# A change to a kernel

A Trainium2 kernel in raw Bass. Each change is traced through the code before it is run; then its result is given, and at the end why.

## The inputs

From the reference program:

~~~python
D_MODEL = 1024
BATCH = 1
SEQ = 512
DEPTH = 1
N_META = 16
D_MIX = 2 * D_MODEL
D_SSD = D_MIX // 2
SSD_HEAD_DIM = 64
SSD_HEADS = D_SSD // SSD_HEAD_DIM
SSD_GROUPS = 2
SSD_HEADS_PER_GROUP = SSD_HEADS // SSD_GROUPS
SSD_STATE = 128
SSD_CONV = 4
SSD_CHUNK = 256
D_XBC = D_SSD + 2 * SSD_GROUPS * SSD_STATE
D_S5 = D_MIX - D_SSD
S5_GROUP_WIDTH = 16
S5_GROUPS = D_S5 // S5_GROUP_WIDTH
S5_STATE = 64
D_FF = 4 * D_MODEL
D_IN_PROJ = D_SSD + D_XBC + SSD_HEADS + D_S5
NORM_EPS = 1e-5
DT_MIN = 0.001
DT_MAX = 0.1
_first_inputs = first_inputs
_narrow_inputs = first_inputs
DEPTH_2 = 2
CTX_LEN = 256
GRID_W = 64
CONV_DIM = 512
CONV_K = 31
NA_HEADS = 8
HEAD_DIM = 64
NA_DIM = NA_HEADS * HEAD_DIM
NA_KH_MAX = 8
NA_KW = 16
ROPE_THETA = 10000.0
FFN_DIM = 2816
FFN_CONV_K = 3
N_BRANCH = 2
EPS = 1e-6
GLU_END = 2 * CONV_DIM
QKV_END = GLU_END + 3 * NA_DIM
IN_DIM = QKV_END + N_BRANCH * D_MODEL
_drawn_inputs = setup_inputs
def setup_inputs(seed=0):
    out = dict(first_inputs(seed))
    for name, value in second_inputs(seed + 1).items():
        if name != "x":
            out[name + "_2"] = value
    return out
def setup_inputs(seed=0):
    import zlib
    import numpy as np
    out = dict(_drawn_inputs(seed))
    spreads = {}
    factors = {'lam_re': 6.675,
     'ctx_2': 2.748,
     'norm1_g_2': 8.0,
     'conv_dw_b_2': 8.0,
     'conv_ln_g_2': 8.0,
     'conv_ln_b_2': 8.0,
     'na_rpb_2': 8.0,
     'norm2_g_2': 6.392,
     'ffn_dw_b_2': 6.896,
     'final_norm_g_2': 2.837}
    for name, (base, spread) in spreads.items():
        noise = np.random.default_rng([zlib.crc32(name.encode()), seed]).standard_normal(out[name].shape)
        drawn = base * np.exp(spread * noise) if base else spread * noise
        out[name] = jnp.asarray(drawn.astype(out[name].dtype))
    for name, factor in factors.items():
        out[name] = (out[name] * factor).astype(out[name].dtype)
    return out
~~~

## The kernel

This version passes the check below. Parts that the changes do not touch are left out, as marked.

~~~python
import itertools
import math
import numpy as np
import concourse.bass as bass
import concourse.mybir as mybir
from concourse.alu_op_type import AluOpType as ALU
F32 = mybir.dt.float32
F32R = mybir.dt.float32r
ACT = mybir.ActivationFunctionType
AX = mybir.AxisListType
P = 128
DM = 1024
NT = DM // P
SEQ, N_META = 512, 16
TM = SEQ + N_META
HALF = TM // 2
SSD_HEADS, HEAD, STATE = 16, 64, 128
XBC_TILES = (DM + 4 * STATE) // P
CHUNK = 128
NCH = 5
FRONT = NCH * CHUNK - TM
S5_G, S5_H, S5_P = 64, 16, 64
LB = 8
# ... lines 24 to 29 left out
CTX = 256
# ... lines 31 to 41 left out
R = 4
CREDIT = 4
U_U, U_DT, U_XBC, U_Z = 0, 8, 9, 21
U_OUT1, U_GLU, U_OUT2, U_FF = 29, 37, 53, 61
N_B1 = U_FF + 4 * 16
N_ADA = 2 * 48
ADA_SSD = 36
# ... lines 49 to 59 left out
    at = 0
# ... lines 61 to 69 left out
NVEC = vec_layout()
CONST = {"ident": 0, "ones": 128, "ones512": 256, "tri": 384, "rot": 512, "cos": 640, "sin": 1152, "keep": 1664}
NCONST = 1664 + NCH * CHUNK
class Steps:
    def __init__(self, sem, names, first=0):
        self.sem, self.names, self.n = sem, names, len(names)
# ... lines 76 to 82 left out
    def past(self, step, i=0, back=0):
        return (i + (self.first + CREDIT - back)) * self.n + self.names.index(step) + 1
def build(nc, A, out, ud, yd, pd):
    base, K = 16640, 1024
    def at(name, shape, offset, dt=F32):
        assert base + offset + int(np.prod(shape[1:])) * 4 <= 229368, name
        return nc.alloc_sbuf_tensor_at(name, shape, dt, offset=base + offset, align_bytes=4)
# ... lines 90 to 97 left out
    whi = at("whi", [P, R, 8, P], 16 * K, F32R)
    wlo = at("wlo", [P, R, 8, P], 32 * K, F32R)
    wada = at("wada", [P, RA, 8, P], 16 * K)
    O_H, O_HC, O_X = 48 * K, 64 * K, 72 * K
    res = at("res", [P, NT, SEQ], O_H)
# ... lines 103 to 110 stand in the diff
    h1 = at("h1", [P, NT, SEQ], O_HH)
    hlo = at("hlo", [P, NT, SEQ], O_HL, F32R)
    O_C = O_HL + 16 * K
    cst = at("cst", [P, NCONST], O_C)
    O_V = O_C + NCONST * 4
    vec = at("vec", [P, NVEC], O_V)
    O_M = O_V + NVEC * 4
# ... lines 118 to 124 stand in the diff
    ps = nc.alloc_psum_tensor("ps", [P, 8, 512], F32)
    ident = cst[:, CONST["ident"]:CONST["ident"] + P]
    ones = cst[:, CONST["ones"]:CONST["ones"] + P]
    ones512 = cst[:, CONST["ones512"]:CONST["ones512"] + P]
    tri = cst[:, CONST["tri"]:CONST["tri"] + P]
# ... lines 130 to 132 left out
    keep = cst[0:16, CONST["keep"]:CONST["keep"] + NCH * CHUNK]
    def col(name, k=0):
        return vec[:, bass.ds(VEC[name][0] + k, 1)]
# ... lines 136 to 147 left out
    s_out = sem("out_landed")
# ... lines 149 to 162 left out
    def ada_worked(eng, u):
        s, rnd = ada_slot(u)
        if u < ADA_RAW:
            eng.wait_ge(lo_done[s], rnd + 1)
        else:
            eng.wait_ge(ada_used, u - ADA_RAW + 1)
    def loop(eng, n, body):
        if n == 1:
            body(0)
# ... lines 172 to 177 stand in the diff
        return ap if T <= 512 else ap.rearrange("p (a b) -> p a b", a=2)
    def split_hi(act, g, i=0, rb=0):
        if g >= N_UNITS or whole(g):
            return
        s, rnd = slot(g, i, rb)
        act.wait_ge(landed[s], (raw_round(g, i, rb) + 1) * 16)
        act.wait_ge(unit_done[s], rnd + 1)
        act.activation(whi[:, s], wraw[:, s], ACT.Copy).then_inc(hi_done[s], 1)
# ... lines 186 to 191 left out
    def pool_units(pool, U, n, per=4):
# ... lines 193 to 196 left out
    def act_units(act, U, n, per=4):
# ... lines 198 to 211 left out
    def pe_unit(pe, g, i, rb, xh, xl, T, nk=8, dual=False, wide=False, c0=0, more=None):
        s, rnd = slot(g, i, rb)
        (here if whole(g) else hi_split)(pe, g, i, rb)
        pe.wait_ge(acc_free[s], rnd + 1)
        def product(w, x, kt, start, stop):
            parts = [(s + R * (kt // 4), 0, T)] if dual else parts_of(s, T, wide)
            for bank, a, b in parts:
                last = pe.matmul(ps[:, bank, 0:b - a], w[:, s, kt], x[:, kt, c0 + a:c0 + b], start=start, stop=stop)
            if more:
                last = second(pe, s, w, more[x is xl], kt, start, stop)
            return last
        if whole(g):
            for kt in range(nk):
                last = product(wraw, xh, kt, kt % 4 == 0 if dual else kt == 0, kt % 4 == 3 if dual else kt == nk - 1)
            last.then_inc(unit_done[s], 1)
            return
        for kt in range(nk):
            product(whi, xh, kt, kt % 4 == 0 if dual else kt == 0, False)
            product(whi, xl, kt, False, False)
        lo_split(pe, g, i, rb)
        for kt in range(nk):
            last = product(wlo, xh, kt, False, kt % 4 == 3 if dual else kt == nk - 1)
        last.then_inc(unit_done[s], 1)
    def second(pe, s, w, part, kt, start, stop):
        return pe.matmul(ps[:, R + s, 0:CTX], w[:, s, kt], part[:, kt], start=start, stop=stop)
    def pe_quad(pe, g, i, rb, xh, xl, T, nk=8, hi=None, lo=None, wide=False, c0=0, more=None, between=None, held=None, early=None):
        tail = nk - 2
        def product(j, w, x, kt, start=False, stop=False):
# ... lines 240 to 266 left out
        for kt in range(tail):
# ... lines 268 to 311 left out
    NS = SC + 32 * K
    nsq = at("nsq", [P, 2, TM], NS)
    nacc = at("nacc", [P, TM], NS + 8 * TM)
    nrs = at("nrs", [P, TM], NS + 12 * TM)
    ntt = at("ntt", [P, 2, TM], NS + 16 * TM)
    nst = at("nst", [P, 2, 5], NS + 24 * TM)
    n_sq, n_acc, n_sum, n_root, n_rec, n_row, n_t, n_hi, n_lo, n_fin = (
# ... lines 319 to 322 left out
    def token_tiles(T):
        return [(j, min(P, T - j * P)) for j in range(-(-T // P))]
    def squares(n):
        return NT * (n - (1 if n > NORM["ssd"] else 0))
# ... lines 327 to 329 left out
            act.wait_ge(n_acc.sem, n_acc.past("acc", squares(n) + kt - 2))
        act.activation(nsq[:, kt % 2, 0:T], src(kt), ACT.Square).then_inc(n_sq.sem, 1)
    def norm_add(dve, n, kt, T):
        a = nacc[:, 0:T]
        dve.wait_ge(n_sq.sem, n_sq.past("sq", squares(n) + kt))
        if kt == 0:
            if n:
                dve.wait_ge(n_sum.sem, n_sum.past("sum", n - 1))
            dve.tensor_copy(a, nsq[:, 0, 0:T]).then_inc(n_acc.sem, 1)
        else:
            dve.drain()
            dve.tensor_tensor(a, a, nsq[:, kt % 2, 0:T], ALU.add).then_inc(n_acc.sem, 1)
    def norm_act(act, n, T, eps, split=True, shift=None, dst=None, sums=6, one=False):
        norm_root_act(act, n, T, eps, sums)
        if T > 512:
            act.wait_ge(n_row.sem, n_row.past("row", n))
            act.activation(flat(nrs[:, 0:T], T), ps[:, 6:8, 0:HALF], ACT.Copy).then_inc(n_root.sem, 1)
# ... lines 347 to 352 stand in the diff
        if T > P:
            ins = act.activation(nst[:, 0, 0:T // P], ps[:, sums, 0:T // P], ACT.Sqrt, bias=col(eps))
        if tail:
            ins = act.activation(nst[0:tail, 0, T // P:T // P + 1], ps[0:tail, 6, T // P:T // P + 1], ACT.Sqrt, bias=col(eps)[0:tail])
        ins.then_inc(n_root.sem, 1)
# ... lines 358 to 364 stand in the diff
        r = norm_row_dve(dve, n, SEQ)
# ... lines 366 to 368 left out
    def raw_lo_dve(dve, n, kt, src, g, hi, lo):
        dve.wait_ge(n_hi.sem, n_hi.past("hi", hi_before[n] + kt))
        dve.scalar_tensor_tensor(lo[:, kt, 0:SEQ], src(kt), g(kt), hi[:, kt, 0:SEQ].bitcast(F32), ALU.mult, ALU.subtract).then_inc(n_lo.sem, 1)
# ... lines 372 to 377 stand in the diff
            last = pe.matmul(ps[0:w, bank, j:j + 1], nacc[:, j * P:j * P + w], ones[:, 0:1], start=True, stop=True)
        last.then_inc(n_sum.sem, 1)
    def norm_rows_pe(pe, n, T):
        pe.wait_ge(n_rec.sem, n_rec.past("rec", n))
        for j, w in token_tiles(T):
            for lo, hi in [(j * P, j * P + w)] if T <= 512 or j != 2 else [(256, 264), (264, 384)]:
                bank, at0 = (7, 0) if T <= 512 else (6, 0) if lo < HALF else (7, HALF)
                last = pe.matmul(ps[:, bank, lo - at0:hi - at0], nst[0:w, 1, j:j + 1].to_broadcast([w, P]),
                                 ident[0:w, lo - j * P:hi - j * P], start=True, stop=True)
        last.then_inc(n_row.sem, 1)
    def norm_dve(dve, n, src, T, gain, split=True, shift=None, dst=None, one=False):
# ... lines 389 to 407 left out
    def norm_in_place_dve(dve, n, src, T, gain):
        r = norm_row_dve(dve, n, T)
        for kt in range(NT):
            dve.scalar_tensor_tensor(src(kt), src(kt), gain(kt), r, ALU.mult, ALU.mult).then_inc(n_fin.sem, 1)
# ... lines 412 to 418 stand in the diff
            dve.scalar_tensor_tensor(t(kt), src(kt), gain(kt), r, ALU.mult, ALU.mult).then_inc(n_t.sem, 1)
        scaled(0)
        for kt in range(NT):
# ... lines 422 to 424 left out
            dve.wait_ge(n_hi.sem, n_hi.past("hi", h0 + kt))
# ... lines 426 to 432 left out
    NORM = {"mix": 0, "ssd": 1, "s5": 2, "mlp": 3, "c0a": 4, "final1": 5, "l0a": 6, "c0b": 7, "l0b": 8,
            "c1a": 9, "l1a": 10, "l1b": 11, "final2": 12}
# ... lines 435 to 443 left out
    g1 = lambda name: (lambda kt: colr(name, 1, kt))
    rsrc = lambda kt: res[:, kt]
    def normed(name):
        return dict(hi=lambda pe, kt: pe.wait_ge(n_hi.sem, n_hi.past("hi", hi_before[NORM[name]] + kt)),
                    lo=lambda pe, kt: pe.wait_ge(n_lo.sem, n_lo.past("lo", lo_before[NORM[name]] + kt)))
# ... lines 449 to 471 left out
        pe_quad(pe, U_U, 0, 0, xhi, xlo, TM, wide=True, **normed("mix"))
        loop_u(U_U + R, 1, TM)
        pe_unit(pe, U_DT, 0, 0, xhi, xlo, TM, wide=True)
# ... lines 475 to 522 left out
        dve.wait_ge(s_dta.sem, s_dta.past("exp"))
# ... lines 524 to 551 left out
    f_c, f_r = steps("ada_turned", "cols"), steps("ada_scalar", "rows", "ada")
# ... lines 553 to 564 left out
    def ada_rows(act, a):
# ... lines 566 to 568 left out
        for part in range(3):
            h = slice(32 * part + 32, 32 * part + 34)
# ... lines 571 to 577 stand in the diff
        act.activation(mod[:, :].rearrange("p l m c -> p (l m c)")[:, 24 * a:24 * a + 24].rearrange("p (a j c) -> p a j c", a=3, j=4),
                       cols, ACT.Copy).then_inc(f_r.sem, 1)
    def ada_turn(pe, a):
        pe.wait_ge(f_r.sem, f_r.past("rows", a))
        pe.wait_ge(f_r.sem, f_r.past("ada", a, 1))
# ... lines 583 to 586 left out
    ADA_END = {1: 3, 3: 4, 4: 5, 6: 6, 7: 7}
    def ada_dve(dve):
        dve.wait_ge(f_r.sem, f_r.past("ada", NT - 1))
# ... lines 590 to 676 left out
        pe.wait_ge(d_sq.sem, d_sq.past("sq", c - 1))
        for kt in range(NT):
# ... lines 679 to 694 left out
                    pe.wait_ge(f_r.sem, f_r.past("ada", c - 3))
# ... lines 696 to 761 left out
        for kt in range(NT):
# ... lines 763 to 796 left out
        last = dve.tensor_tensor(xdt[:, :], ps[:, 0:2].rearrange("p a (h d) -> p (a h) d", d=HEAD),
                                 adt[:, c, 1].unsqueeze(2).to_broadcast([P, 16, HEAD]), ALU.mult)
# ... lines 799 to 855 left out
        for kt in range(NT):
            raw_lo_dve(dve, NORM["ssd"], kt, ysrc, g1("g_ssd"), hhi, hlo)
    ysrc = lambda kt: Y[:, kt]
    def add_pe(pe, U, n, xh, xl, T, nk=8, hi=None, lo=None, more=None):
        pe_quad(pe, U, 0, 0, xh, xl, T, nk, hi=hi, lo=lo, more=more)
        loop(pe, n - 1, lambda i: [pe_unit(pe, U + R + j, i, 1, xh, xl, T, nk, more=more) for j in range(4)])
    def add_unit_dve(dve, g, i, rb, m, dst, T, gate=None, other=None, r=None):
# ... lines 863 to 876 left out
    def add_dve(dve, U, n, dst, T, gate=None, other=None):
        loop(dve, n, lambda i: [add_unit_dve(dve, U + j, i, 1, i * 4 + j, dst, T, gate, other) for j in range(4)])
        dve.drain()
    def add_norm_dve(dve, U, n, dst, T, gate=None):
        for m in range(NT):
# ... lines 882 to 890 stand in the diff
# ... lines 891 to 921 left out
    yk = at("yk", [P, 2, 8, SEQ // 8], Z2 + 20160)
# ... lines 923 to 938 left out
    s_yw = [sem(f"s5_y_written{b}") for b in range(2)]
    s_yr = [sem(f"s5_y_landed{i}") for i in range(NT)]
# ... lines 941 to 944 left out
    f_a, f_g, f_h = steps("s5_head_copied", "bat", "kac"), steps("s5_gelu", "g"), steps("s5_hi", "hi")
# ... lines 946 to 966 left out
        act.activation(m8, q(X1), ACT.Exp, scale=8.0).then_inc(e_pa.sem, 1)
# ... lines 968 to 970 left out
        act.activation(q(CN), q(Q1), ACT.Sin, bias=col("halfpi"), scale=-1.0).then_inc(e_pa.sem, 1)
# ... lines 972 to 1043 left out
        ins = eng.tensor_copy(ej[:, :, pr, LB * LB], e2[:, :, LB, pr])
# ... lines 1045 to 1117 left out
        dve.wait_ge(f_h.sem, f_h.past("hi", i))
# ... lines 1119 to 1135 left out
        pe.wait_ge(f_r.sem, f_r.past("ada", max([a for k, a in ADA_END.items() if k <= i - 3], default=2)))
# ... lines 1137 to 1161 left out
        pe.wait_ge(f_v.sem, f_v.past("sp", i))
# ... lines 1163 to 1223 left out
    def s5_move(act, i):
        act.wait_ge(f_ka.sem, f_ka.past("ka", i))
        for k in range(LB):
            act.dma_start(mt[16 * k:16 * k + 16, i % 2, :, 16 * k:], ka[:, :, 0:LB - k].rearrange("p g k h -> p g (k h)")).then_inc(f_d[i % 2], 16)
# ... lines 1228 to 1233 stand in the diff
        s5_kernel_act(act, 0)
# ... lines 1235 to 1237 left out
        for i in range(NT):
            if i + 1 < NT:
                s5_move(act, i + 1)
# ... lines 1241 to 1248 stand in the diff
            act.activation(yk[:, i % 2].rearrange("p (q g) c -> p g q c", g=2),
# ... lines 1250 to 1269 stand in the diff
        out_done = lambda e, kt: e.wait_ge(acc_free[(U_GLU + 2 * kt) % R], read_out(U_GLU + 2 * kt))
        src = lambda kt: s5o[:, kt]
        for m in range(NT):
# ... lines 1273 to 1277 left out
            act.activation(sgl[:, m % 2], ps[:, s, :], ACT.Sigmoid, bias=col("b_glu", m + 8)).then_inc(acc_free[s], 1)
# ... lines 1279 to 1288 stand in the diff
        n, src = NORM["s5"], lambda kt: s5o[:, kt]
        for m in range(NT):
# ... lines 1291 to 1294 left out
            ins = dve.scalar_tensor_tensor(s5o[:, m].rearrange("p (c k) -> p k c", k=LB), ps[:, s, :].rearrange("p (k c) -> p k c", k=LB),
# ... lines 1296 to 1305 stand in the diff
        n = NORM["mlp"]
        added = lambda e, kt: e.wait_ge(acc_free[(U_OUT2 + kt) % R], read_out(U_OUT2 + kt))
        for m in range(NT):
            split_hi(act, U_OUT2 + m + R)
            if m:
                norm_square(act, n, m - 1, rsrc, SEQ, added)
        s, rnd = slot(U_OUT2 + NT - 1)
# ... lines 1313 to 1319 stand in the diff
        n = NORM["mlp"]
        r = raw_row_dve(dve, NORM["s5"])
        for m in range(NT):
            add_unit_dve(dve, U_OUT2 + m, 0, 0, m, res, SEQ, r=r)
            if m:
# ... lines 1325 to 1331 stand in the diff
        pe_quad(pe, U, 0, 0, xh, xl, SEQ, early=sums, between=lambda: norm_rows_pe(pe, NORM[n], SEQ), **normed(n))
        for j in range(R):
            if late and j == R - 1:
                late()
            pe_unit(pe, U + R + j, 0, 0, xh, xl, SEQ)
# ... lines 1337 to 1345 left out
    rv = at("rv", [P, 2, SEQ], SC + 4 * K)
# ... lines 1347 to 1356 stand in the diff
                    lo=lambda pe, kt: pe.wait_ge(m_l.sem, m_l.past("lo", c * 8 + (8 * b + kt))))
# ... lines 1358 to 1385 left out
        for kt in range(NT):
# ... lines 1387 to 1391 left out
    def mlp_dve(dve, context):
# ... lines 1393 to 1404 left out
                dve.wait_ge(m_h.sem, m_h.past("hi", c * 8 + m))
# ... lines 1406 to 1419 left out
        norm_scale_dve(dve, first, context.src, CTX, context.gain(0), context.modv(0), one=True)
# ... lines 1421 to 1423 left out
        for m in range(R, NT):
            norm_add(dve, NORM["final1"], m, SEQ)
        norm_rec_dve(dve, NORM["final1"], SEQ)
# ... lines 1427 to 1435 stand in the diff
    vraw = at("vraw", [P, SEQ], O_HL + 14 * K)
    biasb = at("biasb", [P, 4, 2, 2 * P], SC + 40 * K + 768)
    ct = at("ct", [P, SEQ], O_C + 4 * CONST["keep"])
    sm = at("sm", [P, 3, 4], SC + 48 * K + 768)
    lst = at("lst", [P, 2, 4], SC + 48 * K + 832)
    ub = at("ub", [P, 4, SEQ + 2 * PADT], SC + 32 * K)
    co = at("co", [P, 4, SEQ], O_HL)
    cn = at("cn", [P, 4, SEQ], SC + 32 * K)
    gs = at("gs", [P, 2, SEQ], O_HH + 8 * K)
    mhi = at("mhi", [P, NT, SEQ], SC, F32R)
    m1 = at("m1", [P, NT, SEQ], SC)
# ... lines 1447 to 1457 left out
    xkhi = at("xkhi", [P, NT, CTX], SC + 24 * K, F32R)
    xklo = at("xklo", [P, NT, CTX], O_HL + 8 * K, F32R)
# ... lines 1460 to 1466 left out
    class Pass:
        def __init__(self, key, layer, lat, U):
# ... lines 1469 to 1479 left out
            def s(name, *names, passes):
                if name not in shared:
                    shared[name] = steps(name, *names)
                return shared[name].part(passes if full or name[:2] == "v_" else 0)
# ... lines 1484 to 1486 left out
            self.c_v = s("conv_v", "acc", "cen0", "cen1", "cen2", "cen3", "t", passes=1)
            self.c_a, self.c_p = s("conv_a", "sq0", "sq1", "sq2", "sq3", "root", passes=1), s("conv_p", "mu", "var", "row", passes=1)
# ... lines 1489 to 1496 stand in the diff
            n_ffn = FF2_TILES if lat else 0
# ... lines 1498 to 1505 left out
        def norm(self, k):
            return NORM[f"{self.key}{'ab'[k]}"]
# ... lines 1508 to 1527 left out
        for kt in range(NT):
# ... lines 1529 to 1545 left out
        for kt in range(NT):
# ... lines 1547 to 1568 left out
    def pe_filler(pe, p, g):
# ... lines 1570 to 1574 left out
        if p.one:
            for kt in range(NT):
                last = pe.matmul(o, wraw[:, s, kt], x1[:, kt, 0:p.T], start=kt == 0, stop=kt == NT - 1)
# ... lines 1578 to 1588 stand in the diff
        if i is None:
# ... lines 1590 to 1605 left out
    def scores_pe(pe, p, n):
# ... lines 1607 to 1610 left out
        pe.wait_ge(p.a_exp.sem, p.a_exp.past("exp", n, 1))
# ... lines 1612 to 1620 left out
        last.then_inc(p.a_s.sem, 1)
    def turn_pe(pe, p, n):
        pe.wait_ge(p.a_sc.sem, p.a_sc.past("scaled", n))
        if p.one and n == 0:
            pe.wait_ge(n_fin.sem, n_fin.past("fin", NT - 1))
# ... lines 1626 to 1632 stand in the diff
        qT, kT, vT = heads[hp]
        pe.wait_ge(p.a_pt.sem, p.a_pt.past("copied", n))
# ... lines 1635 to 1637 left out
                pe.wait_ge(p.o_a.sem, p.o_a.past("hi", hp - 1))
            elif hp:
                pe.wait_ge(p.o_v.sem, p.o_v.past("lo", hp - 1))
        for b in range(p.nb):
            for h in range(2):
# ... lines 1643 to 1646 left out
                last = pe.matmul(ps[64 * h:64 * h + 64, 2, j * P:(j + 1) * P], v, pT[:, h, b * P:(b + 1) * P],
# ... lines 1648 to 1668 stand in the diff
        for g in range(p.U + 8, p.U + 8 + PRE):
# ... lines 1670 to 1674 left out
            held = g
        for n in range(p.N + 2):
# ... lines 1677 to 1682 left out
            for g in fillers(p, n) if n < p.N else [p.U + 28 + n - p.N]:
# ... lines 1684 to 1686 left out
                held = g
        all_freed(pe, p.U + 30)
        if p.one:
            pe.wait_ge(p.o_a.sem, p.o_a.past("hi", 3))
# ... lines 1691 to 1697 stand in the diff
# ... lines 1698 to 1700 left out
        if k == "gate":
            if h % 4 == 0:
                act.wait_ge(p.a_pv.sem, p.a_pv.past("values", h // 4 * p.nj + p.nj - 1))
# ... lines 1704 to 1717 left out
    def copied_act(act, p, n):
        act.wait_ge(p.a_turn.sem, p.a_turn.past("turned", n))
        act.wait_ge(p.a_pv.sem, p.a_pv.past("values", n, 1))
        act.activation(pT[:, :, 0:p.W], ps[:, 6:8, 0:p.W], ACT.Copy).then_inc(p.a_pt.sem, 1)
    def exps_act(act, p, n):
        hp, j = divmod(n, p.nj)
        act.wait_ge(p.a_max.sem, p.a_max.past("max", n))
        if p.lat and hp < 3:
            act.dma_start(biasb[:, j], A["attn_bias"][p.l, hp + 1][:, :, j]).then_inc(s_bias[j], 16)
        act.wait_ge(p.a_turn.sem, p.a_turn.past("turned", n, 1))
        for h in range(2):
# ... lines 1729 to 1734 stand in the diff
        act.activation(grid(o) if p.lat else o, bycol(src) if p.lat else src, ACT.Copy).then_inc(p.o_a.sem, 1)
# ... lines 1736 to 1738 left out
    def mix_act(act, p):
        T = p.T
# ... lines 1741 to 1752 left out
        for g in range(p.U + 8, p.U + 8 + PRE - 1):
# ... lines 1754 to 1759 stand in the diff
                copied_act(act, p, n - 1)
            if n < p.N:
# ... lines 1762 to 1769 left out
# ... lines 1770 to 1775 stand in the diff
        act.wait_ge(p.c_p.sem, p.c_p.past("var"))
        act.activation(lst[:, 0, 0:T // P], ps[:, 7, 0:T // P], ACT.Sqrt, bias=col("eps6")).then_inc(p.c_a.sem, 1)
        for m in range(4):
            act.wait_ge(p.c_n.sem, p.c_n.past("n", m))
            if p.one:
                act.activation(h1[:, m, 0:T], lsq[:, m, 0:T], ACT.Silu, bias=colr(f"lnb{p.l}", 1, m)).then_inc(p.c_h.sem, 1)
# ... lines 1782 to 1818 left out
    def top_dve(dve, p, n):
        hp, j = divmod(n, p.nj)
        dve.wait_ge(p.a_s.sem, p.a_s.past("scores", n))
# ... lines 1822 to 1827 left out
        dve.tensor_reduce(sm[:, 0, c:c + 2], ps[:, 4:6, 0:p.W], AX.X, ALU.max, negate=True).then_inc(p.a_max.sem, 1)
# ... lines 1829 to 1839 stand in the diff
# ... lines 1840 to 1849 left out
        T, l = p.T, p.l
# ... lines 1851 to 1884 left out
        dve.wait_ge(p.a_pv.sem, p.a_pv.past("values", p.N - 1))
# ... lines 1886 to 1909 left out
            dve.wait_ge(p.c_h.sem, p.c_h.past("hi", m))
            dve.tensor_tensor(hlo[:, m, 0:T], cn[:, m, 0:T], hhi[:, m, 0:T].bitcast(F32), ALU.subtract).then_inc(p.c_lo.sem, 1)
    def conv_mean_pe(pe, p):
        pe.wait_ge(p.c_v.sem, p.c_v.past("acc"))
# ... lines 1914 to 1920 left out
        pe.wait_ge(p.c_r.sem, p.c_r.past("rec"))
# ... lines 1922 to 1925 left out
        T, l = p.T, p.l
# ... lines 1927 to 1948 left out
        def product(g, w, x, kt, start=False, stop=False):
# ... lines 1950 to 1972 left out
        for kt in range(4):
            pe.wait_ge(p.c_h.sem, p.c_h.past("hi", kt))
# ... lines 1975 to 1995 left out
                norm_square(act, then.norm(0), kt, then.src, then.T, lambda e, kt: e.wait_ge(n_fin.sem, n_fin.past("fin", NT - 1)))
# ... lines 1997 to 2004 left out
        T = p.T
        all_freed(dve, p.U + 36)
        def lo(m):
            dve.wait_ge(p.m_h.sem, p.m_h.past("hi", m))
# ... lines 2009 to 2027 left out
        U = p.U + 52
# ... lines 2029 to 2031 left out
    def ffn_pe(pe, p, q):
        for U, D, t0, n in ffn_units(p):
# ... lines 2034 to 2044 stand in the diff
                last_down_pe(pe, D, n, p.T, ready)
            elif q:
# ... lines 2047 to 2059 left out
        for kt in range(nk):
# ... lines 2061 to 2064 left out
    def last_down_pe(pe, D, nk, T, ready):
        c1 = passes[2]
        hi, lo = h2hi[:, :, SEQ:], h2lo[:, :, SEQ:]
        pe_quad(pe, D, 0, 0, h2hi, h2lo, T, nk, more=(hi, lo), **ready)
        for j in range(R):
            context_alone_pe(pe, D + R + j, hi, lo, nk).then_inc(x_done, 1)
        for j in range(R):
# ... lines 2072 to 2074 left out
            elif j == 1:
                norm_rows_pe(pe, c1.norm(0), CTX)
# ... lines 2077 to 2082 stand in the diff
            if kt < R:
                e.wait_ge(acc_free[(D + kt) % R], read_out(D + kt))
            else:
                e.wait_ge(x_added, kt - R + 1)
        for kt in range(NT):
# ... lines 2088 to 2090 left out
        for kt in range(NT):
# ... lines 2092 to 2096 left out
    def last_down_dve(dve, D, p, q):
        c1 = passes[2]
# ... lines 2099 to 2105 left out
        for kt in range(NT):
# ... lines 2107 to 2110 left out
        norm_scale_dve(dve, n, c1.src, CTX, c1.gain(0), c1.modv(0), (xkhi, xklo), also=lambda kt: add(1) if kt == 2 else add(2) if kt == 5 else None)
# ... lines 2112 to 2114 left out
        pe_quad(pe, p.U + 44, 0, 0, mhi, mlo, p.T, hi=lambda pe, kt: pe.wait_ge(p.m_h.sem, p.m_h.past("hi", kt)),
                lo=lambda pe, kt: pe.wait_ge(p.m_l.sem, p.m_l.past("lo", kt)))
# ... lines 2117 to 2121 left out
        U = p.U + 52
# ... lines 2123 to 2247 left out
    def norm_all(eng, p, k):
        name = p.key + "ab"[k]
        n = NORM[name]
        shift = p.modv(3 * k)
        def act_part(act):
            if name in SUMS:
                for kt in range(NT):
                    norm_square(act, n, kt, p.src, p.T, SUMS[name])
            norm_act(act, n, p.T, "eps6", True, shift, dst=(xkhi, xklo) if p.key == "c1" else None)
        def dve_part(dve):
            if name in SUMS:
                for kt in range(NT):
                    norm_add(dve, n, kt, p.T)
            norm_dve(dve, n, p.src, p.T, p.gain(k), True, shift, dst=(xkhi, xklo) if p.key == "c1" else None)
        return {"act": act_part, "pe": lambda pe: norm_pe(pe, n, p.T), "dve": dve_part}[eng]
# ... lines 2263 to 2270 left out
    with nc.Block() as block:
        @block.sync
        def _(sp):
# ... lines 2274 to 2326 left out
            for i in range(NT):
                a = ADA_SSD + ADA_HEAD + 8 * i
                for j in range(8):
                    if i + 1 < NT:
                        load_ada(a + j)
                    if j == 3 and i + 2 < NT:
# ... lines 2333 to 2338 stand in the diff
            segment(N_B1 + R, N_B1 + R, N_WHOLE - R)
            segment(WHOLE[1], N_B1, R)
            segment(WHOLE[1] + R, N_B1 + R, N_LAYER - R)
# ... lines 2342 to 2350 stand in the diff
            norm_pe(pe, NORM["mix"], TM)
            proj_pe(pe)
# ... lines 2353 to 2362 stand in the diff
                    kv_pe(pe, p, passes[3])
# ... lines 2364 to 2366 left out
                if p.one:
                    pe_quad(pe, p.U + 44, 0, 0, m1, mlo, p.T, hi=lambda pe, kt: pe.wait_ge(p.m_w.sem, p.m_w.past("w", kt)))
# ... lines 2369 to 2373 left out
                    ffn_pe(pe, p, passes[0])
# ... lines 2375 to 2383 stand in the diff
            act.dma_start(vec[:, :], A["vecs"]).then_inc(s_cst, 16)
            s5_exp_act(act)
            for kt in range(NT):
                norm_square(act, NORM["mix"], kt, lambda kt: xin[:, kt], TM, lambda e, kt: e.wait_ge(s_in[kt // 2], 16))
# ... lines 2388 to 2402 left out
            for p in passes:
# ... lines 2404 to 2413 left out
                else:
                    add_norm_act(act, p.U + 44, p.norm(1), p.src, p.T)
                    norm_all("act", p, 1)(act)
                    ffn_act(act, p, None)
            norm_act(act, NORM["final2"], SEQ, "eps6", split=False)
        @block.vector
        def _(dve):
            s5_param_dve(dve)
            for kt in range(NT):
                norm_add(dve, NORM["mix"], kt, TM)
# ... lines 2424 to 2647 left out
~~~

## The check

Each version is built for the chip and then run in the instruction-level simulator with its race detector on. The run must end, and the outputs must be finite and agree with the reference within bounds. A version can fail by a data race, a semaphore race, a deadlock, NaN or inf, wrong values, a read of memory that it has not written, or a refusal by the build. The simulator fills memory that was never written with NaN and refuses most reads of bytes that still belong to an earlier tile.

## Change 1, to the kernel above

~~~diff
--- before.py
+++ after.py
@@ -103,8 +103,10 @@
     resc = at("resc", [P, NT, CTX], O_HC)
     XB = NT * TM * 4
     xhi = at("xhi", [P, NT, TM], O_X, F32R)
-    x1 = at("x1", [P, NT, TM], O_X)
     xlo = at("xlo", [P, NT, TM], O_X + XB, F32R)
+    xah = at("xah", [P, NT, SEQ], O_X, F32R)
+    xal = at("xal", [P, NT, SEQ], O_X + 16 * K, F32R)
+    x1 = at("x1", [P, NT, SEQ], O_X)
     O_HH = O_X + 2 * XB
     O_HL = O_HH + 16 * K
     hhi = at("hhi", [P, NT, SEQ], O_HH, F32R)
@@ -118,7 +120,7 @@
     mod = at("mod", [P, 2, 48, 2], O_M)
     cs = at("cs", [P, 8, 2], O_M + 768)
     gm = at("gm", [P, 2, 2, 8, 2], O_M + 832)
-    O_KC = O_M + 832 + 256
+    O_KC = -(-(base + O_M + 832 + 256) // 64) * 64 - base
     kctx = at("kctx", [P, 4, CTX], O_KC)
     vctx = at("vctx", [P, 2, CONV], O_KC + 4 * K)
     SC = O_KC + 8 * K
@@ -172,6 +174,8 @@
         else:
             with eng.Fori(0, n) as i:
                 body(i)
+    def halves(T):
+        return (xah, xal) if T <= SEQ else (xhi, xlo)
     def acc(s, T):
         return ps[:, 2 * s, 0:T] if T <= 512 else ps[:, 2 * s:2 * s + 2, 0:HALF]
     def flat(ap, T):
@@ -347,6 +351,8 @@
         if split:
             for kt in range(NT):
                 norm_hi_act(act, n, kt, T, shift, dst, one)
+    def root_ahead(act):
+        act.activation(nst[:, 0, 4:5], col("eps6"), ACT.Sqrt)
     def norm_root_act(act, n, T, eps, sums=6):
         act.wait_ge(n_sum.sem, n_sum.past("sum", n))
         tail = T % P
@@ -358,7 +364,7 @@
     def norm_hi_act(act, n, kt, T, shift=None, dst=None, one=False):
         act.wait_ge(n_t.sem, n_t.past("t", t_before[n] + kt))
         b = shift(kt) if shift else 0.0
-        act.activation((x1 if one else (dst or (xhi, xlo))[0])[:, kt, 0:T], ntt[:, kt % 2, 0:T], ACT.Identity, bias=b).then_inc(n_hi.sem, 1)
+        act.activation((x1 if one else (dst or halves(T))[0])[:, kt, 0:T], ntt[:, kt % 2, 0:T], ACT.Identity, bias=b).then_inc(n_hi.sem, 1)
     def raw_hi_act(act, n, kt, src, g, dst):
         act.activation(dst[:, kt, 0:SEQ], src(kt), ACT.Copy, scale=g(kt)).then_inc(n_hi.sem, 1)
     def raw_row_dve(dve, n):
@@ -372,6 +378,14 @@
     def norm_pe(pe, n, T):
         norm_sums_pe(pe, n, T)
         norm_rows_pe(pe, n, T)
+    def norm_last_sums_pe(pe, n, T, bank=6):
+        pe.wait_ge(n_acc.sem, n_acc.past("acc", squares(n) + NT - 2))
+        for j, w in token_tiles(T):
+            pe.matmul(ps[0:w, bank, j:j + 1], nacc[:, j * P:j * P + w], ones[:, 0:1], start=True, stop=False)
+        pe.wait_ge(n_sq.sem, n_sq.past("sq", squares(n) + NT - 1))
+        for j, w in token_tiles(T):
+            last = pe.matmul(ps[0:w, bank, j:j + 1], nsq[:, (NT - 1) % 2, j * P:j * P + w], ones[:, 0:1], start=False, stop=True)
+        last.then_inc(n_sum.sem, 1)
     def norm_sums_pe(pe, n, T, bank=6):
         pe.wait_ge(n_acc.sem, n_acc.past("acc", squares(n) + NT - 1))
         for j, w in token_tiles(T):
@@ -412,7 +426,7 @@
         dve.drain()
     def norm_scale_dve(dve, n, src, T, gain, shift=None, dst=None, one=False, also=None):
         r = norm_row_dve(dve, n, T)
-        yhi, ylo = dst or (xhi, xlo)
+        yhi, ylo = dst or halves(T)
         h0 = hi_before[n]
         t = lambda kt: ntt[:, kt % 2, 0:T]
         def scaled(kt):
@@ -571,7 +585,7 @@
             ins = act.activation(ar[h], ps[h, ada_bank(a), :], ACT.Copy)
         ins.then_inc(f_r.sem, 1)
     def turned_bank(a):
-        return 3 if a < ADA_SSD // 12 else 0
+        return 3 if a < ADA_SSD // 12 or a == NT - 1 else 0
     def ada_cols(act, a):
         act.wait_ge(f_c.sem, f_c.past("cols", a))
         cols = ps[:, turned_bank(a), 0:24].rearrange("p (j a c) -> p a j c", j=4, a=3)
@@ -882,9 +896,11 @@
             add_unit_dve(dve, U + m, 0, 0, m, dst, T, gate)
             if m:
                 norm_add(dve, n, m - 1, T)
-        norm_add(dve, n, NT - 1, T)
+        dve.wait_ge(n_sum.sem, n_sum.past("sum", n))
+        dve.nop().then_inc(n_acc.sem, 1)
     def add_norm_act(act, U, n, src, T):
         added = lambda e, kt: e.wait_ge(acc_free[(U + kt) % R], read_out(U + kt))
+        root_ahead(act)
         for m in range(NT):
             split_hi(act, U + m + R)
             if m:
@@ -1228,6 +1244,12 @@
     def s5_hi(act, i):
         act.wait_ge(s_yr[i], 16)
         act.activation(hhi[:, i], yf[:, i % 2], ACT.Copy).then_inc(f_h.sem, 1)
+    def s5_y_out(eng, i):
+        eng.wait_ge(f_g.sem, f_g.past("g", i))
+        if i >= 2:
+            eng.wait_ge(s_yr[i - 2], 16)
+        for k in range(LB):
+            eng.dma_start(yd[i % 2].rearrange("(g h) (k c) -> k h g c", g=8, k=LB)[k], yk[16 * k:16 * k + 16, i % 2]).then_inc(s_yw[i % 2], 16)
     def s5_act(act):
         act.wait_ge(s_m0, 1)
         s5_bat_act(act, 0)
@@ -1241,8 +1263,9 @@
             if i in ADA_END:
                 ada_rows(act, ADA_END[i])
             if i == NT - 1:
-                for g in range(U_GLU, U_GLU + R):
+                for g in range(U_GLU, U_GLU + R - 1):
                     split_hi(act, g)
+                ada_cols(act, ADA_END[i])
             act.wait_ge(f_y.sem, f_y.past("y", i))
             if i >= 2:
                 act.wait_ge(s_yw[i % 2], 128 * (i // 2))
@@ -1250,20 +1273,23 @@
                            ps[:, 6:8, 0:4 * (NBW - 1)].rearrange("p g (q c) -> p g q c", q=4), ACT.Gelu).then_inc(f_g.sem, 1)
             if i + 2 < NT:
                 s5_bat_act(act, i + 2)
-            act.wait_ge(f_g.sem, f_g.past("g", i))
-            if i >= 2:
-                act.wait_ge(s_yr[i - 2], 16)
-            for k in range(LB):
-                act.dma_start(yd[i % 2].rearrange("(g h) (k c) -> k h g c", g=8, k=LB)[k], yk[16 * k:16 * k + 16, i % 2]).then_inc(s_yw[i % 2], 16)
+            if i + 1 < NT:
+                s5_y_out(act, i)
+            else:
+                split_hi(act, U_GLU + R - 1)
             if i + 2 < NT:
                 s5_kernel_act(act, i + 2)
             if i:
                 s5_hi(act, i - 1)
-            if i in ADA_END:
+            if i in ADA_END and i + 1 < NT:
                 ada_cols(act, ADA_END[i])
         s5_hi(act, NT - 1)
     sgl = at("sgl", [P, 2, SEQ], SC + 16 * K)
     s5o = at("s5o", [P, NT, SEQ], SC)
+    def glu_hi_pe(pe, kt):
+        if kt == 1:
+            pe.wait_ge(f_r.sem, f_r.past("ada", NT - 1))
+        pe.wait_ge(f_h.sem, f_h.past("hi", kt))
     def glu_act(act):
         act.wait_ge(f_l.sem, f_l.past("lo", NT - 1))
         n = NORM["s5"]
@@ -1279,10 +1305,10 @@
             split_hi(act, g + 1 + R)
             if m:
                 out_done(act, m - 1)
-                raw_hi_act(act, n, m - 1, src, g1("g_s5"), xhi)
+                raw_hi_act(act, n, m - 1, src, g1("g_s5"), xah)
                 norm_square(act, n, m - 1, src, SEQ, out_done)
         out_done(act, NT - 1)
-        raw_hi_act(act, n, NT - 1, src, g1("g_s5"), xhi)
+        raw_hi_act(act, n, NT - 1, src, g1("g_s5"), xah)
         norm_square(act, n, NT - 1, src, SEQ, out_done)
         norm_root_act(act, n, SEQ, "eps5")
     def glu_dve(dve):
@@ -1296,10 +1322,10 @@
                                            col("b_glu", m), sgl[:, m % 2].rearrange("p (k c) -> p k c", k=LB), ALU.add, ALU.mult)
             ins.then_inc(acc_free[s], 1)
             if m:
-                raw_lo_dve(dve, n, m - 1, src, g1("g_s5"), xhi, xlo)
+                raw_lo_dve(dve, n, m - 1, src, g1("g_s5"), xah, xal)
                 norm_add(dve, n, m - 1, SEQ)
         dve.drain()
-        raw_lo_dve(dve, n, NT - 1, src, g1("g_s5"), xhi, xlo)
+        raw_lo_dve(dve, n, NT - 1, src, g1("g_s5"), xah, xal)
         norm_add(dve, n, NT - 1, SEQ)
         norm_rec_dve(dve, n, SEQ)
     def out2_act(act):
@@ -1313,7 +1339,7 @@
         act.wait_ge(unit_done[s], rnd + 2)
         for kt in range(NT):
             added(act, kt)
-            raw_hi_act(act, n, kt, rsrc, g1("g_mlp"), xhi)
+            raw_hi_act(act, n, kt, rsrc, g1("g_mlp"), xah)
         norm_square(act, n, NT - 1, rsrc, SEQ, added)
         norm_root_act(act, n, SEQ, "eps5")
     def out2_dve(dve):
@@ -1325,7 +1351,7 @@
                 norm_add(dve, n, m - 1, SEQ)
         dve.drain()
         for kt in range(NT):
-            raw_lo_dve(dve, n, kt, rsrc, g1("g_mlp"), xhi, xlo)
+            raw_lo_dve(dve, n, kt, rsrc, g1("g_mlp"), xah, xal)
         norm_add(dve, n, NT - 1, SEQ)
         norm_rec_dve(dve, n, SEQ)
     def raw_pe(pe, U, n, xh, xl, sums, late=None):
@@ -1347,10 +1373,10 @@
     def mlp_pe(pe):
         n = NORM["mlp"]
         def chunk(c, b, last=False):
-            pe_quad(pe, U_FF + 16 * b, c, 4, xhi, xlo, SEQ, early=None if b else lambda: norm_sums_pe(pe, n, SEQ),
+            pe_quad(pe, U_FF + 16 * b, c, 4, xah, xal, SEQ, early=None if b else lambda: norm_sums_pe(pe, n, SEQ),
                     between=None if b else lambda: norm_rows_pe(pe, n, SEQ), **normed("mlp"))
             for j in range(4):
-                pe_unit(pe, U_FF + 16 * b + 4 + j, c, 4, xhi, xlo, SEQ)
+                pe_unit(pe, U_FF + 16 * b + 4 + j, c, 4, xah, xal, SEQ)
             if last:
                 norm_sums_pe(pe, NORM["c0a"], CTX)
             pe_quad(pe, U_FF + 16 * b + 8, c, 4, hhi, hlo, SEQ, hi=lambda pe, kt: pe.wait_ge(m_h.sem, m_h.past("hi", c * 8 + (8 * b + kt))),
@@ -1427,9 +1453,6 @@
     heads = [(at(f"qT{h}", [P, SEQ], SC + 8 * K * h), at(f"kT{h}", [P, 6 * P], SC + 8 * K * h + 2 * K),
               at(f"vT{h}", [P, 6, P], SC + 8 * K * h + 5 * K)) for h in range(4)]
     pex = at("pex", [P, 2, SEQ], O_HH)
-    dg0 = at("dg0", [P, P], O_C + 4 * CONST["tri"])
-    dg1 = at("dg1", [P, P], O_C + 4 * CONST["keep"] + 2048)
-    dg = (dg0[:, :], dg1[:, :])
     pT = at("pT", [P, 2, SEQ], O_HH + 4 * K)
     raw = at("raw", [P, 2, SEQ], O_HH + 12 * K)
     rt = at("rt", [P, SEQ], O_HL + 12 * K)
@@ -1489,8 +1512,8 @@
             self.c_r = s("conv_reciprocal", "rec", passes=1)
             self.c_n, self.c_h, self.c_lo = s("conv_scaled", "n", passes=4), s("conv_hi", "hi", passes=4), s("conv_lo", "lo", passes=4 * two)
             self.c_g = s("conv_taps", "conv", passes=self.taps - 1)
-            self.a_s, self.a_max, self.a_exp, self.a_sc, self.a_turn, self.a_pt, self.a_pv = (
-                s(f"attn_{k}", k, passes=self.N) for k in ("scores", "max", "exp", "scaled", "turned", "copied", "values"))
+            self.a_s, self.a_max, self.a_exp, self.a_rec, self.a_sc, self.a_turn, self.a_pt, self.a_pv = (
+                s(f"attn_{k}", k, passes=self.N) for k in ("scores", "max", "exp", "rec", "scaled", "turned", "copied", "values"))
             self.o_a, self.o_v = s("aout_hi", "hi", passes=4), s("aout_lo", "lo", passes=4 * two)
             self.m_v, self.m_l = s("merge_v", "v", passes=8 * two), s("merge_lo", "lo", passes=8 * two)
             self.m_h, self.m_w = s("merge_h", "hi", passes=8 * two), s("merge_whole", "w", passes=8 - 8 * two)
@@ -1578,11 +1601,11 @@
             last.then_inc(unit_done[s], 1)
             return
         for kt in range(NT):
-            pe.matmul(o, whi[:, s, kt], xhi[:, kt, 0:p.T], start=kt == 0, stop=False)
-            pe.matmul(o, whi[:, s, kt], xlo[:, kt, 0:p.T], start=False, stop=False)
+            pe.matmul(o, whi[:, s, kt], xah[:, kt, 0:p.T], start=kt == 0, stop=False)
+            pe.matmul(o, whi[:, s, kt], xal[:, kt, 0:p.T], start=False, stop=False)
         lo_split(pe, g, 0, 0)
         for kt in range(NT):
-            last = pe.matmul(o, wlo[:, s, kt], xhi[:, kt, 0:p.T], start=False, stop=kt == NT - 1)
+            last = pe.matmul(o, wlo[:, s, kt], xah[:, kt, 0:p.T], start=False, stop=kt == NT - 1)
         last.then_inc(unit_done[s], 1)
     def pe_post(pe, p, g):
         i = post_of(p, g)
@@ -1626,7 +1649,7 @@
         pe.wait_ge(p.a_pt.sem, p.a_pt.past("copied", n, 1))
         for h in range(2):
             for b in range(p.nb):
-                last = pe.matmul(ps[:, 6 + h, b * P:(b + 1) * P], pex[:, h, b * P:(b + 1) * P], dg[h], start=True, stop=True)
+                last = pe.transpose(ps[:, 6 + h, b * P:(b + 1) * P], pex[:, h, b * P:(b + 1) * P], ident)
         last.then_inc(p.a_turn.sem, 1)
     def values_pe(pe, p, n):
         hp, j = divmod(n, p.nj)
@@ -1648,21 +1671,21 @@
                                  start=b == 0, stop=b == p.nb - 1)
         last.then_inc(p.a_pv.sem, 1)
     def whole_of(p, x):
-        return {id(xhi): x1, id(hhi): h1, id(mhi): m1}[id(x)] if p.one else x
+        return {id(xah): x1, id(hhi): h1, id(mhi): m1}[id(x)] if p.one else x
     def mix_pe(pe, p):
-        xh = whole_of(p, xhi)
+        xh = whole_of(p, xah)
         if p.one:
-            pe_quad(pe, p.U, 0, 0, xh, xlo, p.T, between=lambda: norm_sums_pe(pe, NORM["final1"], SEQ), **normed(p.key + "a"))
+            pe_quad(pe, p.U, 0, 0, xh, xal, p.T, between=lambda: norm_sums_pe(pe, NORM["final1"], SEQ), **normed(p.key + "a"))
             norm_rows_pe(pe, NORM["final1"], SEQ)
         elif p.l == 0:
             normed(p.key + "a")["hi"](pe, NT - 1)
             normed(p.key + "a")["lo"](pe, NT - 1)
             for j in range(R):
-                pe_unit(pe, p.U + j, 0, 0, xh, xlo, p.T)
+                pe_unit(pe, p.U + j, 0, 0, xh, xal, p.T)
         else:
-            pe_quad(pe, p.U, 0, 0, xh, xlo, p.T, **normed(p.key + "a"))
+            pe_quad(pe, p.U, 0, 0, xh, xal, p.T, **normed(p.key + "a"))
         for j in range(4):
-            pe_unit(pe, p.U + R + j, 0, 0, xh, xlo, p.T)
+            pe_unit(pe, p.U + R + j, 0, 0, xh, xal, p.T)
         if p.key == "l1":
             context_values_pe(pe, passes[2])
         held = None
@@ -1691,7 +1714,7 @@
         else:
             pe.wait_ge(p.o_v.sem, p.o_v.past("lo", 3))
         for g in range(p.U + 30, p.U + 36):
-            pe_unit(pe, g, 0, 0, xh, xlo, p.T)
+            pe_unit(pe, g, 0, 0, xh, xal, p.T)
         conv_mean_pe(pe, p)
     def evac_act(act, p, g):
         s, rnd = slot(g)
@@ -1729,6 +1752,13 @@
             c = 2 * (n % 2) + h
             ins = act.activation(pex[:, h, 0:p.W], ps[:, 4 + h, 0:p.W], ACT.Exp, bias=sm[:, 0, c:c + 1], accum_out=sm[:, 1, c:c + 1])
         ins.then_inc(p.a_exp.sem, 1)
+    def scale_act(act, p, n):
+        c = 2 * (n % 2)
+        act.wait_ge(p.a_rec.sem, p.a_rec.past("rec", n))
+        for h in range(2):
+            x = pex[:, h, 0:p.W]
+            ins = act.activation(x, x, ACT.Copy, scale=sm[:, 2, c + h:c + h + 1])
+        ins.then_inc(p.a_sc.sem, 1)
     def out_hi_act(act, p, hp):
         src, o = ps[:, 2, 0:p.T], whole_of(p, hhi)[:, 4 + hp, 0:p.T]
         act.wait_ge(p.a_pv.sem, p.a_pv.past("values", hp * p.nj + p.nj - 1))
@@ -1754,6 +1784,8 @@
             evac_act(act, p, g)
         late = [p.U + 8 + PRE - 1]
         for n in range(p.N + 2):
+            if 0 < n <= p.N:
+                scale_act(act, p, n - 1)
             for g in late:
                 evac_act(act, p, g)
             if 0 < n <= p.N:
@@ -1770,6 +1802,7 @@
             late = now[-1:]
         for g in range(p.U + 29, p.U + 36):
             evac_act(act, p, g)
+        root_ahead(act)
         for m in range(4):
             act.wait_ge(p.c_v.sem, p.c_v.past(f"cen{m}"))
             act.activation(lsq[:, m, 0:T], cn[:, m, 0:T], ACT.Square).then_inc(p.c_a.sem, 1)
@@ -1829,11 +1862,7 @@
     def scale_dve(dve, p, n):
         c = 2 * (n % 2)
         dve.wait_ge(p.a_exp.sem, p.a_exp.past("exp", n))
-        dve.reciprocal(sm[:, 2, c:c + 2], sm[:, 1, c:c + 2])
-        dve.drain()
-        for h in range(2):
-            ins = dve.tensor_scalar(dg[h], ident, sm[:, 2, c + h:c + h + 1], None, ALU.mult)
-        ins.then_inc(p.a_sc.sem, 1)
+        dve.reciprocal(sm[:, 2, c:c + 2], sm[:, 1, c:c + 2]).then_inc(p.a_rec.sem, 1)
     def out_lo_dve(dve, p, hp):
         src, o, h = ps[:, 2, 0:p.T], hlo[:, 4 + hp, 0:p.T], hhi[:, 4 + hp, 0:p.T].bitcast(F32)
         dve.wait_ge(p.o_a.sem, p.o_a.past("hi", hp))
@@ -2034,11 +2063,11 @@
             up = U if t0 else U + R
             more = (xchi, xclo) if q else None
             if not t0 and q:
-                pe_quad(pe, U, 0, 0, xhi, xlo, p.T, held=3, **normed(p.key + "b"))
+                pe_quad(pe, U, 0, 0, xah, xal, p.T, held=3, **normed(p.key + "b"))
                 first_context_pe(pe, U, q, 3).then_inc(unit_done[3], 1)
             elif not t0:
-                pe_quad(pe, U, 0, 0, xhi, xlo, p.T, **normed(p.key + "b"))
-            loop(pe, (D - up) // R, lambda i: [pe_unit(pe, up + j, i, 1, xhi, xlo, p.T, more=more) for j in range(4)])
+                pe_quad(pe, U, 0, 0, xah, xal, p.T, **normed(p.key + "b"))
+            loop(pe, (D - up) // R, lambda i: [pe_unit(pe, up + j, i, 1, xah, xal, p.T, more=more) for j in range(4)])
             ready = dict(hi=lambda pe, kt: pe.wait_ge(p.f_h.sem, p.f_h.past("hi", t0 + kt)),
                          lo=lambda pe, kt: pe.wait_ge(p.f_v.sem, p.f_v.past("lo", t0 + kt)))
             if q and t0 + n == FF2_TILES:
@@ -2077,6 +2106,7 @@
     def last_down_act(act, D):
         c1 = passes[2]
         n = c1.norm(0)
+        root_ahead(act)
         for j in range(R):
             split_hi(act, D + j + R)
         def added(e, kt):
@@ -2333,6 +2363,7 @@
                         s5_load(sp, i + 2)
                 if i == NT - 3:
                     segment(U_GLU, U_GLU, R)
+            s5_y_out(sp, NT - 1)
             s5_y_back(sp, NT - 1)
             segment(U_GLU + R, U_GLU + R, N_B1 - U_GLU - R)
             segment(N_B1, N_B1, R)
@@ -2342,9 +2373,10 @@
             for j in range(8):
                 load(U_KV + j, N_B1 + N_LAYER + 8 + 3 * (j % 4) + 1 + j // 4)
             segment(U_KV + 8, N_B1 + N_LAYER, N_LAYER)
-            sp.wait_ge(n_fin.sem, n_fin.past("fin", 2 * NT - 1))
-            sp.dma_start(out, res[:, :]).then_inc(s_out, 16)
-            sp.wait_ge(s_out, 16)
+            for kt in range(0, NT, 2):
+                sp.wait_ge(n_fin.sem, n_fin.past("fin", NT + kt + 1))
+                sp.dma_start(out[:, kt:kt + 2], res[:, kt:kt + 2]).then_inc(s_out, 16)
+            sp.wait_ge(s_out, 16 * (NT // 2))
         @block.tensor
         def _(pe):
             pe.wait_ge(s_cst, 32)
@@ -2353,10 +2385,9 @@
             ssd_pe(pe)
             raw_pe(pe, U_OUT1, "ssd", hhi, hlo, lambda: raw_sums_ssd(pe), lambda: s5_first_pe(pe))
             s5_pe(pe)
-            pe.wait_ge(f_r.sem, f_r.past("ada", NT - 1))
-            add_pe(pe, U_GLU, 4, hhi, hlo, SEQ, hi=lambda pe, kt: pe.wait_ge(f_h.sem, f_h.past("hi", kt)),
+            add_pe(pe, U_GLU, 4, hhi, hlo, SEQ, hi=lambda pe, kt: glu_hi_pe(pe, kt),
                    lo=lambda pe, kt: pe.wait_ge(f_l.sem, f_l.past("lo", kt)))
-            raw_pe(pe, U_OUT2, "s5", xhi, xlo, lambda: norm_sums_pe(pe, NORM["s5"], SEQ))
+            raw_pe(pe, U_OUT2, "s5", xah, xal, lambda: norm_sums_pe(pe, NORM["s5"], SEQ))
             mlp_pe(pe)
             for p in passes:
                 if p.key == "c1":
@@ -2375,9 +2406,11 @@
                 else:
                     add_pe(pe, p.U + 44, 2, mhi, mlo, p.T, hi=lambda pe, kt: pe.wait_ge(p.m_h.sem, p.m_h.past("hi", kt)),
                            lo=lambda pe, kt: pe.wait_ge(p.m_l.sem, p.m_l.past("lo", kt)))
-                    norm_all("pe", p, 1)(pe)
+                    norm_last_sums_pe(pe, p.norm(1), p.T)
+                    norm_rows_pe(pe, p.norm(1), p.T)
                     ffn_pe(pe, p, None)
-            norm_pe(pe, NORM["final2"], SEQ)
+            norm_last_sums_pe(pe, NORM["final2"], SEQ)
+            norm_rows_pe(pe, NORM["final2"], SEQ)
         @block.scalar
         def _(act):
             act.dma_start(cst[:, 0:256], A["consts"][:, 0:256]).then_inc(s_cst, 16)
~~~

### Trace

1. The hunks in order.
 - `xah`, `xal` and a narrower `x1`: new views over the `xhi`/`xlo` region.
 - `O_KC` is rounded up to 64 bytes; `halves(T)` picks a view pair.
 - `root_ahead`: ACT writes `nst[:, 0, 4:5]`.
 - `norm_hi_act` and `norm_scale_dve` go through `halves`.
 - `norm_last_sums_pe`: PE sums `nacc` and the last `nsq` into bank 6, columns j.
 - `turned_bank`: last adaLN block moves from bank 0 to bank 3.
 - `add_norm_dve`: the last add becomes a wait on `n_sum` and a nop that increments `n_acc`; `add_norm_act` calls `root_ahead`.
 - `s5_y_out`: the last y store moves to SP; in `s5_act`, `ada_cols` and one `split_hi` move; `glu_hi_pe` carries the ada wait.
 - GLU, out2, mlp, mix and ffn use `xah`/`xal`.
 - `dg0`/`dg1` go; softmax scaling moves to ACT (`scale_act`, `a_rec`) and the turn becomes `pe.transpose`.
 - The output store is cut in four; the merge and final2 norms use the new sums.

2. Views. XB = 8·528·4 = 16896. `xah` covers O_X to +16384 and `xal` +16384 to +32768, inside 2·XB = 33792, so neither reaches `hhi`. Is a pair written under one layout and read under the other? `norm_hi_act` with T = 512 or 256 and no `dst` writes `xah` or `x1`, both with row stride 512. `norm_scale_dve`, `raw_hi_act` and `raw_lo_dve` write `xah`/`xal`, and `mix_pe`, `mlp_pe`, `raw_pe` and `ffn_pe` read them. T = 528 keeps `xhi`/`xlo`. `whole_of` keys on `id(xah)` and is called with `xah`. Closed on the printed lines. The alignment adds at most 63 bytes.

3. `root_ahead` writes column 4 of `nst[:, 0]`. That column matters only where T % P is non-zero, T = 528, the mix norm, which is far past. The source is a constant. Closed.

4. Attention. For n = 0: `exps_act` writes `pex` and `sm[:, 1, 0:2]`; DVE waits on exp 0, takes the reciprocal and increments `a_rec`. At n = 1 ACT runs `scale_act(0)` after rec 0, in place, and increments `a_sc`; PE waits scaled 0 and transposes; ACT runs `copied_act(0)` after turned 0, then `exps_act(1)`, which waits turned for step 0. At n = N, `scale_act(N-1)` still runs, and n = N+1 skips it. Could `sm[:, 2]` be overwritten while read? Step n+2 reuses it after exp n+2, which follows scale n on ACT. The transposes are fp32 in and out with the `ident` operand, into PSUM. Closed.

5. S5 store. For i = 7, SP waits g 7 and `s_yr[5]`, then issues eight DMAs on `s_yw[1]`. Could counts from i = 5 mix with them? ACT waits `s_yw[1]` ≥ 384 before gelu 7, so stores 1, 3 and 5 have landed before g 7. Closed. The output store: `fin` passes NT+2, NT+4, NT+6 and NT+8, and one final wait for 64 covers four DMAs of 16. An intermediate count is never waited on, so the Trainium skill's warning about a shared DMA semaphore does not bite.

6. Bank 3 at the S5 to GLU hand-over. `ada_cols(act, 7)` reads `ps[:, 3, 0:24]`. Does PE write bank 3 before the read ends? The old wait stood before `add_pe`; now it stands in `glu_hi_pe` at `kt == 1`. U_GLU = 37, and 39 % 4 = 3, so the unit on bank 3 is 39, the third of the quad. Its `split_hi` comes before `ada_cols` on ACT; only unit 40's split comes after. A kt = 0 product of unit 39 needs `f_h` for hi 0, long past. The inner order of `pe_quad` and its waits for the splits are left out, so whether this product is ordered after `ada_cols` cannot be settled. It stays a possible race.

7. The nop. In `add_norm_dve` DVE waits `n_sum`, which PE raises after reading `nacc` and `nsq[:, 1]`. The following norm's square kt = 1 waits for acc entry squares(n)+7, the nop's, so `nsq[:, 1]` is free by then. Does PE wait for that nop? It waits `n_acc` for NT-2 = 6 and `n_sq` for 7 only, so no cycle where the new PE function is paired. The callers of `add_norm_dve` are left out. Closed for the printed pairs.

8. The sums themselves. The first loop is
 `pe.matmul(ps[0:w, bank, j:j + 1], nacc[...], ones[:, 0:1], start=True, stop=False)` for every j, then the second adds `nsq[:, 1]` with `start=False`. With T = 512, `token_tiles` gives j = 0..3, w = 128, all in bank 6, all four quadrants. Do four groups opened together survive each other's start? The Trainium skill's PSUM page says that a first matmul clears the written bits of the whole 2 KiB bank on the quadrants it writes, keeping the data, and that a later matmul without it overwrites where the bit is clear.
 Run by hand:
 - j = 0: bits cleared, column 0 written, bit 0 set.
 - j = 1: all bits cleared, bit 0 with them; bit 1 set.
 - j = 2: bit 1 cleared; bit 2 set.
 - j = 3: bit 2 cleared; only bit 3 set.
 Second loop, `start=False`: columns 0, 1 and 2 have clear bits and are overwritten by the sum of `nsq[:, 1]` alone, the squares of tile kt = 7. Column 3 has its bit set and adds correctly.
 The old `norm_sums_pe` used start and stop on one matmul per column, so nothing depended on the bits.

9. Consequence. For tokens 0..383 the square sum holds one feature tile of eight instead of all. The root is about √8 ≈ 2.8 times too small and its reciprocal about 2.8 times too large. The numbers stay positive and finite. For final2 the row multiplies the residual in `norm_in_place_dve` and goes straight to `out`, so three quarters of the output tokens are scaled by about 2.8. The l1 merge norm of the else branch has the same error first. No later line rescales it.

10. Weighing. The wrong sums of step 8 occur on every schedule and no semaphore is involved. The bank 3 overlap of step 6 would come earlier in the run, but depends on hidden lines of `pe_quad`. The forecast is finite, wrong outputs, with a race at the GLU hand-over as the second possibility.

Verdict before the run: it gives wrong values (chance of passing: 6 in 100).

### Result

The version failed with a data race.

~~~text
PsumBankConflict: PSUM bank conflict (core 0): PE WRITE(ps) and the earlier Activation READ(ps) both use PSUM bank 3, partitions 0-31, and nothing orders them: the earlier instruction is Activation instruction #476 and engine PE is only synchronized with Activation instructions through #475.
Prior Instruction I-14432 : ACT Activation wait:S[ada_turned]>=12 out=[dt.float32@mod_65_set+168:[[192, 128], [1, 24]]] in=[dt.float32@ps_set+1536:[[4096, 128], [2, 3], [6, 4], [1, 2]], 0, 1, 0] func=ActivationFunctionType.Copy  update:S[ada_scalar]++1
Current Instruction I-3473 :  PE Matmult wait:S[acc_free3]>=10 out=[dt.float32@ps_set+1536:[[4096, 128], [1, 512]]] in=[dt.float32r@hhi_60_set:[[4096, 128], [1, 512]], dt.float32r@whi_50_set+3072:[[4096, 128], [1, 128]]] start_tensor_calc=True stop_tensor_calc=False tile_size=(128, 128) tile_position=(0, 0) 
~~~

## Trying a fix

Step 6 found it: PE's `whi` offset 3072 is slot 3 (unit 39) at `kt` 0, writing bank 3; Activation #476 is `ada_cols`, and PE knows only #475. The wait must precede `kt` 0. Step 8's separate fault needs each sum group closed before the next opens.

~~~diff
--- before.py
+++ after.py
@@ -381,8 +381,7 @@
     def norm_last_sums_pe(pe, n, T, bank=6):
         pe.wait_ge(n_acc.sem, n_acc.past("acc", squares(n) + NT - 2))
+        pe.wait_ge(n_sq.sem, n_sq.past("sq", squares(n) + NT - 1))
         for j, w in token_tiles(T):
             pe.matmul(ps[0:w, bank, j:j + 1], nacc[:, j * P:j * P + w], ones[:, 0:1], start=True, stop=False)
-        pe.wait_ge(n_sq.sem, n_sq.past("sq", squares(n) + NT - 1))
-        for j, w in token_tiles(T):
             last = pe.matmul(ps[0:w, bank, j:j + 1], nsq[:, (NT - 1) % 2, j * P:j * P + w], ones[:, 0:1], start=False, stop=True)
         last.then_inc(n_sum.sem, 1)
@@ -1288,5 +1287,5 @@
     s5o = at("s5o", [P, NT, SEQ], SC)
     def glu_hi_pe(pe, kt):
-        if kt == 1:
+        if kt == 0:
             pe.wait_ge(f_r.sem, f_r.past("ada", NT - 1))
         pe.wait_ge(f_h.sem, f_h.past("hi", kt))
~~~

The hook for `kt` 0 now waits for ada 7 before any GLU product, so bank 3 is free. ACT runs `ada_cols` before gelu 7 and needs no GLU product for it, so no cycle arises. Each sum column is opened and closed in turn, so a later start cannot spoil it, and no count changes. The remaining risk is a fault after the GLU, in left-out callers of `add_norm_dve` or around `root_ahead`. Chance of passing: 82 in 100.

The patched version failed with a data race.

~~~text
RaceCondition: Single-core race (core 0)
WRITE(lsq_173) without proper synchronization with prior op WRITE(nst_74) which is Activation instruction #774, but this WRITE is only synchronized with Activation instructions through #769.
Prior Instruction I-15083 : ACT Activation out=[dt.float32@nst_74_set+4:[[10, 128], [1, 1]]] in=[dt.float32@vec_64_set+151:[[906, 128], [1, 1]], 0, 1, 0] func=ActivationFunctionType.Sqrt 
Current Instruction I-15089 : ACT Activation wait:S[conv_v]>=28 out=[dt.float32@lsq_173_set+1024:[[2048, 128], [1, 256]]] in=[dt.float32@cn_155_set+1024:[[2048, 128], [1, 256]], 0, 1, 0] func=ActivationFunctionType.Square  update:S[conv_a]++1
~~~

### A second try, on top of the first

The first fault is gone; another that it hid now shows. Both instructions are on ACT. Activation #774 is `root_ahead` in `mix_act`, writing `nst[:, 0, 4:5]`; the current one is the 256-wide Square into `lsq[:, 2]` (offset 1024 = 2·512). Its wait on `conv_v` for `cen2` covers Activation only through #769, because DVE has not observed #774. `nst` starts at SC + 32K + 24·528 = SC + 45440, so column 4 is SC + 45456; the left-out `lsq` likely lies over it. The `root_ahead` line added to `mix_act` set this off. The same word also lies inside `biasb`, SC + 41728 to 49920. One repair is a destination no phase uses. With vec's row of 906, O_M is 153128 and `gm` ends at O_M + 1088, 24 bytes before the rounded `O_KC`. One word there serves all three callers, where a wait would serve one.

~~~diff
--- before.py
+++ after.py
@@ -121,5 +121,6 @@
     cs = at("cs", [P, 8, 2], O_M + 768)
     gm = at("gm", [P, 2, 2, 8, 2], O_M + 832)
-    O_KC = -(-(base + O_M + 832 + 256) // 64) * 64 - base
+    root_word = at("root_word", [P, 1], O_M + 832 + 256)
+    O_KC = -(-(base + O_M + 832 + 256 + 4) // 64) * 64 - base
     kctx = at("kctx", [P, 4, CTX], O_KC)
     vctx = at("vctx", [P, 2, CONV], O_KC + 4 * K)
@@ -353,5 +354,5 @@
                 norm_hi_act(act, n, kt, T, shift, dst, one)
     def root_ahead(act):
-        act.activation(nst[:, 0, 4:5], col("eps6"), ACT.Sqrt)
+        act.activation(root_word[:, 0:1], col("eps6"), ACT.Sqrt)
     def norm_root_act(act, n, T, eps, sums=6):
         act.wait_ge(n_sum.sem, n_sum.past("sum", n))
~~~

The early root now writes its own word, which no printed tile covers, so the Square cannot meet it. Base + O_M + 1092 = 170860 still rounds to 170880, so `O_KC` and every later offset stay put. Successive writes of the word are separated by waits on engines that saw later ACT increments, such as the squares before `var`. A fault later in the run, in the merge or final norms with their left-out callers, may still be hidden. Chance of passing: 77 in 100.

The patched version passed the check.

The patched version passed the check and was not run on a chip. It cures both reported races. `kt == 0` holds back all GLU products until `ada_cols` is done, so the `kt` 0 products of units 37 and 38, which do not touch bank 3, wait as well; the sums lose the early start on `nacc`. Try 1's "needs each sum group closed" is too strong: a bank for each group would also do. No run tested that hunk alone. That the hook for `kt` 0 runs before the first product rests on left-out lines of `pe_quad`, and that successive writes of `root_word` are ordered rests on left-out waits; the passing run bears both out. Where `lsq` lies is not printed; that it covers the word follows from the message.

## Why change 1 failed

The message's rule decides the first fault: two engines on one bank and quadrant need an order. The Trainium skill's PSUM page agrees: PE and ACT there at once raise `PSUM_COLLISION`, with colliding reads returning wrong data. PE could also overwrite the columns before they are read. Before the change, the wait for "ada" NT - 1 before `add_pe` protected the read, whichever bank it used. The change put that wait at `kt` 1, while unit 39 already writes bank 3 at `kt` 0.

The second fault has the race detector's rule: two writes by ACT to the same bytes need an order even though they are on one engine, and a wait on another engine's increment covers, of ACT's work, only what that engine had already seen. Before the change, `mix_act` had no early write to `nst` ahead of its squares.

The trace in hindsight. Step 6 found the very pair, then left it as "a possible race", and step 10 ranked it second. The printed code leaned further: `for kt in range(tail):` points to kt outermost, and a wait under `if kt == 1` in `glu_hi_pe` has a purpose only if kt 0 runs without it. Three splits stand before `ada_cols`, one after, so a split queued behind the read could cover bank 0 but not bank 3.

A race that nothing orders is reported whichever way the timing falls, and this one precedes the norms. Step 8's finding of overwritten columns is sound by the zero-region rule, but no run shows them: the first try mended the sums together with the wait. In the patched version each column's group is closed before the next opens.

Step 3 closed `nst` by its column and its constant source only. The question it left out was what else occupies that word when `root_ahead` runs. Its address, SC + 45456, lies inside the printed `biasb`, and the first try's run reported it against `lsq`, whose place is not printed.

To carry over. When a PSUM result is moved to another bank and a whole wait is narrowed to a later kt, find the first matmul that starts in that bank and check which increment it has waited for. A split queued before the read on ACT does not cover the read; one queued after it does. When a write is moved ahead of its old waits, check by address, not by column, what else lives in its bytes at that time.
